# A change to a kernel

A Trainium2 kernel in Tile for eight cores. Each change is traced through the code before it is run; then its result is given, and at the end why.

## The inputs

From the reference program:

~~~python
D_MODEL = 1024
BATCH = 1
SEQ = 256
DEPTH = 2
HEAD_DIM = 64
BLOCK = 128
WINDOW = 128
A_Q_HEADS = 8
A_KV_HEADS = 2
A_GROUP = A_Q_HEADS // A_KV_HEADS
B_HEADS = 4
B_V_DIM = 2 * HEAD_DIM
D_FF = 2816
RMS_EPS = 1e-6
NEG_INF = -1e30
A_Q_COLS = A_Q_HEADS * HEAD_DIM
A_KV_COLS = A_KV_HEADS * HEAD_DIM
B_QK_COLS = B_HEADS * 2 * HEAD_DIM
B_V_COLS = B_HEADS * B_V_DIM
IN_COLS = A_Q_COLS + 2 * A_KV_COLS + 2 * B_QK_COLS + B_V_COLS
MIX_WIDTH = A_Q_COLS + B_V_COLS
SPLITS = list(np.cumsum([A_Q_COLS, A_KV_COLS, A_KV_COLS, B_QK_COLS, B_QK_COLS]))
kernel_name = "hybrid_swa_sink_diffattn_alibi_macaron"
_drawn_inputs = setup_float32
def setup_float32(seed: int = 0) -> dict:
    key = jax.random.key(0)
    ks = jax.random.split(key, 24)
    f32 = jnp.float32
    def nrm(k, shape, scale):
        return jax.random.normal(k, shape, f32) * scale
    def gain(k, shape):
        return 1.0 + 0.02 * jax.random.normal(k, shape, f32)
    return {
        "x": jax.random.normal(ks[0], (BATCH, SEQ, D_MODEL), f32),
        "ffn1_norm": gain(ks[1], (DEPTH, D_MODEL)),
        "ffn1_w_gate": nrm(ks[2], (DEPTH, D_MODEL, D_FF), D_MODEL ** -0.5),
        "ffn1_w_up": nrm(ks[3], (DEPTH, D_MODEL, D_FF), D_MODEL ** -0.5),
        "ffn1_w_down": nrm(ks[4], (DEPTH, D_FF, D_MODEL), D_FF ** -0.5),
        "mix_norm": gain(ks[5], (DEPTH, D_MODEL)),
        "w_in": nrm(ks[6], (DEPTH, D_MODEL, IN_COLS), D_MODEL ** -0.5),
        "sink": nrm(ks[7], (DEPTH, A_Q_HEADS), 0.5),
        "lam_q1": nrm(ks[8], (DEPTH, HEAD_DIM), 0.1),
        "lam_k1": nrm(ks[9], (DEPTH, HEAD_DIM), 0.1),
        "lam_q2": nrm(ks[10], (DEPTH, HEAD_DIM), 0.1),
        "lam_k2": nrm(ks[11], (DEPTH, HEAD_DIM), 0.1),
        "diff_subln": gain(ks[12], (DEPTH, B_V_DIM)),
        "w_out": nrm(ks[13], (DEPTH, MIX_WIDTH, D_MODEL), MIX_WIDTH ** -0.5),
        "ffn2_norm": gain(ks[14], (DEPTH, D_MODEL)),
        "ffn2_w_gate": nrm(ks[15], (DEPTH, D_MODEL, D_FF), D_MODEL ** -0.5),
        "ffn2_w_up": nrm(ks[16], (DEPTH, D_MODEL, D_FF), D_MODEL ** -0.5),
        "ffn2_w_down": nrm(ks[17], (DEPTH, D_FF, D_MODEL), D_FF ** -0.5),
        "final_norm": gain(ks[18], (D_MODEL,)),
    }
def setup_float32(seed=0):
    import zlib
    import numpy as np
    out = dict(_drawn_inputs(seed))
    spreads = {}
    factors = {'ffn1_norm': 4.012,
     'sink': 47.0,
     'lam_q1': 2.725,
     'diff_subln': 18.475,
     'ffn2_norm': 5.64,
     'final_norm': 8.422,
     'lam_k2': 4.095}
    for name, (base, spread) in spreads.items():
        noise = np.random.default_rng([zlib.crc32(name.encode()), seed]).standard_normal(out[name].shape)
        drawn = base * np.exp(spread * noise) if base else spread * noise
        out[name] = __import__('jax').numpy.asarray(drawn.astype(out[name].dtype))
    for name, factor in factors.items():
        out[name] = (out[name] * factor).astype(out[name].dtype)
    return out
def setup_inputs():
    return {k: jnp.asarray(v).astype(jnp.bfloat16) for k, v in setup_float32(0).items()}
~~~

## The kernel

This version passes the check below. Lines that stand in the diff are not repeated here, as marked.

~~~python
from contextlib import ExitStack
import numpy as np
import ml_dtypes
import concourse.bass as bass
from concourse import mybir
GROUPS = [list(range(8))]
M8 = ("core_a", "core_b", "hbm")
BF, F32, I32 = mybir.dt.bfloat16, mybir.dt.float32, mybir.dt.int32
ACT = mybir.ActivationFunctionType
OP = mybir.AluOpType
# ... lines 11 to 18 stand in the diff
    for n in ("ffn1", "ffn2"):
        spec[n + "_w_gate"] = (None, None, M8)
        spec[n + "_w_up"] = (None, None, M8)
        spec[n + "_w_down"] = (None, M8, None)
    return spec
def _tables():
    bf = ml_dtypes.bfloat16
    pos = np.array([r * 32 + h * 16 + t for h in range(2) for r in range(8) for t in range(16)])
    dist = np.abs(pos[:, None] - pos[None, :]).astype(np.float32)
    bias = np.zeros((8, 128, 4, 256), np.float32)
    for c in range(8):
        sa, sb = 2.0 ** (-(c + 1)), 2.0 ** (-2.0 * (c // 2 + 1))
        for h in range(2):
            d = dist[h * 128:(h + 1) * 128]
            bias[c, :, h] = np.where(d <= 128, -sa * d, -1e30)
            rows = d[(c % 2) * 64:(c % 2) * 64 + 64]
            bias[c, :, 2 + h] = -sb * np.concatenate([rows, rows])
# ... lines 36 to 45 stand in the diff
        self.n.append((eng, cost, fn, [d for d in deps if d is not None], rank, lag, rel))
        return len(self.n) - 1
    def run(self, t0=0.0):
        n = self.n
        users = [[] for _ in n]
        left = [len(x[3]) for x in n]
        for i, x in enumerate(n):
            for d in x[3]:
                users[d].append(i)
        ready = [x[6] for x in n]
        avail, free, order = {}, {}, []
        for i, x in enumerate(n):
            free.setdefault(x[0], 0.0)
            if left[i] == 0:
                avail.setdefault(x[0], []).append(i)
        while True:
            best = None
            for e, lst in avail.items():
                if lst:
                    t = max(free[e], min(ready[i] for i in lst))
                    if best is None or t < best[0]:
                        best = (t, e)
            if best is None:
                break
            t, e = best
            i = min((i for i in avail[e] if ready[i] <= t), key=lambda i: (n[i][4], i))
            avail[e].remove(i)
# ... lines 73 to 79 stand in the diff
                    avail.setdefault(n[u][0], []).append(u)
        assert len(order) == len(n)
        for t, i in order:
            n[i][2]()
def kernel(tc, ins, outs):
    nc = tc.nc
    out = outs[0]
    cst_np, bias_np = _tables()
    cst_d = nc.inline_tensor(cst_np, name="cst_tab")
    bias_d = nc.inline_tensor(bias_np, name="bias_tab")
    with ExitStack() as st:
        st.enter_context(tc.manual_schedule(engines={ENG.SP, ENG.PE, ENG.Activation, ENG.DVE}))
        wp = st.enter_context(tc.sbuf_pool(name="w", bufs=1))
# ... lines 93 to 99 stand in the diff
        nc.scalar.dma_start(out=cst[:], in_=cst_d[:])
        ident = cst[:, 0:128]
        sel = {0.5: cst[:, 128:144], 1.0: cst[:, 144:160]}
        pair = cst[:, 160:224]
        ones_d = cst[:, 224:352]
        ones_v = cst[:, 352:480]
        gains_r = [wp.tile([16, 128], BF, name="gains_r0"), wp.tile([40, 128], BF, name="gains_r1")]
        nc.scalar.dma_start(out=gains_r[0][:], in_=ins["ffn1_norm"].rearrange("l d -> (l d)").rearrange("(k p) -> k p", p=128))
        W = {}
        pending = []
        def dma(dst, src):
            return nc.sync.dma_start(out=dst, in_=src)
        def queue_ffn(l, nm):
            wg = wp.tile([128, 8, 352], BF, name=f"wg{l}{nm}")
            wu = wp.tile([128, 8, 352], BF, name=f"wu{l}{nm}")
            wd = wp.tile([128, 3, 1024], BF, name=f"wd{l}{nm}")
            for src, dst in ((nm + "_w_gate", wg), (nm + "_w_up", wu)):
                for k0 in range(0, 8, 2):
                    pending.append((0.55, dst[:, k0:k0 + 2, :],
                                    ins[src][l, k0 * 128:(k0 + 2) * 128, :].rearrange("(k p) f -> p k f", p=128)))
            for f, fw in enumerate(FW):
                pending.append((0.8, wd[0:fw, f, :], ins[nm + "_w_down"][l, f * 128:f * 128 + fw, :]))
            W[l, nm] = (wg, wu, wd)
        spid = nc.sync.partition_id()
        def queue_mix(l):
            wi = wp.tile([128, 8, 576], BF, name=f"wi{l}")
            src = ins["w_in"][l].rearrange("(k p) c -> p k c", p=128)
            for dst0, n, off in ((0, 64, spid * 64), (64, 64, 512 + (spid // 4) * 64),
                                 (128, 128, 768 + (spid // 2) * 128), (256, 128, 1280 + (spid // 2) * 128),
                                 (384, 64, 640 + (spid // 4) * 64), (448, 128, 1792 + (spid // 2) * 128)):
                for k0 in ((0, 4) if n == 128 else (0,)):
                    kn = 4 if n == 128 else 8
                    pending.append((0.73, wi[:, k0:k0 + kn, dst0:dst0 + n], src[:, k0:k0 + kn, bass.ds(off, n)]))
            wo = wp.tile([128, 2, 1024], BF, name=f"wo{l}")
            nc.gpsimd.memset(wo[64:128, 0, :], 0.0)
            pending.append((0.37, wo[0:64, 0, :], ins["w_out"][l, bass.ds(spid * 64, 64), :]))
            pending.append((0.8, wo[:, 1, :], ins["w_out"][l, bass.ds(512 + (spid // 2) * 128, 128), :]))
            W[l, "mix"] = (wi, wo)
        def load(budget, after=None):
            while pending and budget > 0:
                t, dst, src = pending.pop(0)
                budget -= t
                i = dma(dst, src)
                if after is not None:
                    tc.add_manual_dep(i.ins, after.ins.name,
                                      mybir.DependencyInfo(mybir.DependencyClass.Sync, mybir.DependencyReason.DATA),
                                      reason="load behind the send")
                    after = None
        queue_ffn(0, "ffn1")
        load(2.1)
        bias = wp.tile([128, 4, 256], BF, name="bias")
        sink_b = wp.tile([128, 2], BF, name="sink_b")
        lam_r = wp.tile([128, 4, 2, 64], BF, name="lam_r")
        subg_r = wp.tile([2, 128], BF, name="subg_r")
        small = [(0.8, bias[:], bias_d[bass.ds(spid, 1), :, :].rearrange("o p (a b) -> p (o a) b", a=4))]
        for l in range(2):
            small.append((0.1, sink_b[:, l:l + 1], ins["sink"][l, bass.ds(spid, 1)].partition_broadcast(128)))
        for i, n in enumerate(("lam_q1", "lam_k1", "lam_q2", "lam_k2")):
            small.append((0.2, lam_r[:, i, :, :], ins[n][:, :].partition_broadcast(128)))
        small.append((0.1, subg_r[:], ins["diff_subln"][:, :]))
        for r0, n, src in ((0, 16, "mix_norm"), (16, 16, "ffn2_norm"), (32, 8, "final_norm")):
            v = ins[src] if n == 8 else ins[src].rearrange("l d -> (l d)")
            small.append((0.1, gains_r[1][r0:r0 + n, :], v.rearrange("(k p) -> k p", p=128)))
        gains = wp.tile([128, 56], F32, name="gains")
        G_AT = [0, 16, 32, 8, 24, 40, 48]
        subg = wp.tile([128, 2], F32, name="subg")
        q_a, q_bd, o_a, o_b = [], [], [], []
        k_a = wp.tile([128, 2, 128], BF, name="k_a")
        k_b = wp.tile([128, 2, 128], BF, name="k_b")
        nc.gpsimd.memset(k_a[:], 0.0)
        for h in range(2):
            for lst, nm in ((q_a, "q_a"), (q_bd, "q_bd"), (o_a, "o_a"), (o_b, "o_b")):
                t = wp.tile([128, 128], BF, name=f"{nm}{h}")
                nc.gpsimd.memset(t[:], 0.0)
                lst.append(t)
        apid = nc.scalar.partition_id()
        vpid = nc.vector.partition_id()
        queue_mix(0)
        queue_ffn(0, "ffn2")
        queue_ffn(1, "ffn1")
        queue_mix(1)
        queue_ffn(1, "ffn2")
        P = Plan()
        mm = nc.tensor.matmul
        def psb(h, tag, nm, shape):
            return ps.tile(shape, F32, name=nm, tag=f"{tag}{h}")
        def a_cost(n):
# ... lines 187 to 249 stand in the diff
            S = {}
            get_rc = T["rc"]
            def own_mm():
                S["own"] = own = psb(h, "own", f"own{h}_{i}", [128, 512])
                rc = get_rc()
                for k in range(8):
                    mm(own[:, k * 16:(k + 1) * 16], lhsT=rc[0:kdim, k * 128:(k + 1) * 128], rhs=selm,
                       start=True, stop=True, skip_group_check=True)
            def add():
                S["x"] = xn = sb.tile([128, 128], F32, name=f"x{h}_{i}", tag=f"x{h}")
                if i == 0:
                    nc.vector.tensor_copy(xn[:], S["own"][:, 0:128])
                else:
                    nc.vector.tensor_tensor(xn[:], S["own"][:, 0:128], xres[h][:], OP.add)
                xres[h] = xn
            def square():
                S["sq"] = sb.tile([128, 128], BF, name=f"sq{h}_{i}", tag=f"sq{h}")
                nc.scalar.activation(S["sq"][:], S["x"][:], ACT.Square)
            def xg():
                S["xg"] = sb.tile([128, 8, 16], BF if last else F32, name=f"xg{h}_{i}", tag=f"xg{h}{last}")
                nc.vector.tensor_tensor(S["xg"][:], S["x"][:].rearrange("p (k t) -> p k t", k=8),
                                        gains[:, G_AT[i]:G_AT[i] + 8].unsqueeze(2).to_broadcast([128, 8, 16]), OP.mult)
            def ssq():
                for k in range(8):
                    sqk = S["sq"][:, k * 16:(k + 1) * 16]
                    if last:
# ... lines 276 to 335 stand in the diff
            wg, wu, wd = W[l, nm]
# ... lines 337 to 388 stand in the diff
            wi, _ = W[l, "mix"]
# ... lines 390 to 396 stand in the diff
                       T["ev"][:].rearrange("p r (k t) -> p k r t", k=8)[:, s])
# ... lines 398 to 430 stand in the diff
                    prev = P.op("PE", 0.26, qkm(j, part), [prev], rank)
                if j == 0:
                    res += [P.op("ACT", 0.2, ev_qa, [prev], rank), P.op("DVE", 0.2, ev_ka, [prev], rank)]
                elif j == 1:
                    res += [P.op("ACT", 0.3, ev_qb, [prev], rank)]
# ... lines 436 to 442 stand in the diff
            _, wo = W[l, "mix"]
            S = {}
# ... lines 445 to 537 stand in the diff
            for n, (t, dst, src) in enumerate(small):
                dma(dst, src)
                if n % 2:
# ... lines 541 to 558 stand in the diff
                        pr += proj(h, l, TS[h], cur[h], rank + h)
                for h in range(2):
                    r = rank + 2 + h
                    if nm == "mix":
                        y = attn(h, l, TS[h], pr, r)
# ... lines 564 to 569 stand in the diff
~~~

## The check

Each version is built for the chip and then run in the instruction-level simulator with its race detector on. The run must end, and the outputs must be finite and agree with the reference within bounds. A version can fail by a data race, a semaphore race, a deadlock, NaN or inf, wrong values, a read of memory that it has not written, or a refusal by the build. The simulator fills memory that was never written with NaN and refuses most reads of bytes that still belong to an earlier tile. Tile gives a tile its slot at its first write; tiles of one tag take their slots in the order in which the code first writes them, while other ready work may be reordered; a deadlock over slots is found when the kernel is built.

## Change 1, to the kernel above

~~~diff
--- before.py
+++ after.py
@@ -11,8 +11,8 @@
 AX = mybir.AxisListType
 ENG = mybir.EngineType
 EPS = 1e-6
-RSQRT_SEED = float(0x5F3759DF)
 LAM_INIT = [0.8 - 0.6 * float(np.exp(-0.3 * l)) for l in range(2)]
+NK = (257, 256)
 FW = (128, 128, 96)
 def input_shard_spec():
     spec = {"x": (None, M8, None)}
@@ -36,10 +36,11 @@
     eye = np.eye(128, dtype=np.float32)
     sel = np.tile(np.eye(16, dtype=np.float32), (8, 1))
     pair = np.tile(np.eye(64, dtype=np.float32), (2, 1))
-    cst = np.concatenate([eye, sel * 0.25, sel, pair, np.full((128, 128), 1 / 1024.0), np.full((128, 128), 1 / 128.0)], axis=1)
+    cst = np.concatenate([eye, sel * 0.5, sel, pair, np.full((128, 128), 1 / 1024.0), np.full((128, 128), 1 / 128.0)], axis=1)
     return cst.astype(bf), bias.reshape(8, 128, 1024).astype(bf)
 class Plan:
-    HOP = 0.15
+    HOP = 0.19
+    SELF = {"DVE": 0.12, "ACT": 0.15}
     def __init__(self):
         self.n = []
     def op(self, eng, cost, fn, deps=(), rank=0.0, lag=0.0, rel=0.0):
@@ -73,7 +74,7 @@
             free[e] = t + n[i][1]
             order.append((t, i))
             for u in users[i]:
-                hop = self.HOP if n[u][0] != e else 0.0
+                hop = self.HOP if n[u][0] != e else self.SELF.get(e, 0.0)
                 ready[u] = max(ready[u], t + n[i][1] + n[i][5] + hop)
                 left[u] -= 1
                 if left[u] == 0:
@@ -93,7 +94,7 @@
         sb = st.enter_context(tc.sbuf_pool(name="sb", bufs=2))
         ps = st.enter_context(tc.psum_pool(name="ps", bufs=1))
         pid = nc.partition_id()
-        nc.scalar.preload_act_table_set("exp_and_others")
+        nc.scalar.preload_act_table_set("natural_log_exp_and_others")
         xo = wp.tile([16, 2, 1024], BF, name="xo")
         nc.sync.dma_start(out=xo[:], in_=ins["x"][0].rearrange("(h t) d -> t h d", h=2))
         cst = wp.tile([128, cst_np.shape[1]], BF, name="cst")
@@ -187,63 +188,61 @@
             return 0.08 + 0.00083 * n
         def v_cost(n):
             return 0.07 + 0.00104 * n
-        def gains_mm(part):
+        def rows_to_cols(part):
+            n = (16, 40, 2)[part]
+            rows = (*gains_r, subg_r)[part]
+            S = {}
             def f():
-                n = 16 if part == 0 else 40
-                gp = psb(1, "own", f"gp{part}", [128, 512])
-                mm(gp[:, 0:n], lhsT=gains_r[part][:], rhs=ident[0:n, 0:n], start=True, stop=True)
-                nc.vector.tensor_copy(gains[:, 16 * part:16 * part + n], gp[:, 0:n])
+                S["p"] = psb(1, "own", f"gp{part}", [128, 512])
+                mm(S["p"][:, 0:n], lhsT=rows[:], rhs=ident[0:n, 0:n], start=True, stop=True)
+            def g():
+                if part < 2:
+                    nc.vector.tensor_copy(gains[:, 16 * part:16 * part + n], S["p"][:, 0:n])
+                else:
+                    for l in range(2):
+                        nc.vector.tensor_scalar(subg[:, l:l + 1], S["p"][:, l:l + 1], 1.0 - LAM_INIT[l], None, OP.mult)
+            return f, g
+        def transpose_rows(part, rank, **kw):
+            f, g = rows_to_cols(part)
+            return P.op("DVE", 0.2, g, [P.op("PE", 0.1, f, rank=rank, **kw)], rank)
+        gains0 = transpose_rows(0, -1)
+        cvec = []
+        lam_p = wp.tile([128, 2, 2, 64], F32, name="lam_p")
+        lam_s = wp.tile([128, 2, 2], F32, name="lam_s")
+        def setup_lam(i):
+            def f():
+                nc.vector.tensor_tensor(lam_p[:, i], lam_r[:, 2 * i], lam_r[:, 2 * i + 1], OP.mult)
+                nc.vector.tensor_reduce(lam_s[:, i], lam_p[:, i], AX.X, OP.add)
             return f
-        gains0 = P.op("DVE", 0.15, gains_mm(0), rank=-1)
-        nsink2, sink2, cvec = [], [], []
-        def setup_mix():
-            lam_p = wp.tile([128, 2, 2, 64], F32, name="lam_p")
-            lam_s = wp.tile([128, 2, 2], F32, name="lam_s")
-            nc.vector.tensor_tensor(lam_p[:, 0], lam_r[:, 0], lam_r[:, 1], OP.mult)
-            nc.vector.tensor_tensor(lam_p[:, 1], lam_r[:, 2], lam_r[:, 3], OP.mult)
-            nc.vector.tensor_reduce(lam_s[:], lam_p[:], AX.X, OP.add)
-            lam_e = wp.tile([128, 2, 2], F32, name="lam_e")
-            nc.scalar.activation(lam_e[:], lam_s[:], ACT.Exp)
-            for l in range(2):
-                s2 = wp.tile([128, 2], F32, name=f"s2{l}")
-                ns2 = wp.tile([128, 2], F32, name=f"ns2{l}")
-                nc.vector.memset(s2[:, 1:2], -1e30)
-                nc.vector.tensor_copy(s2[:, 0:1], sink_b[:, l:l + 1])
-                nc.vector.tensor_scalar(ns2[:], s2[:], -1.0, None, OP.mult)
-                cv = wp.tile([128, 2], F32, name=f"cv{l}")
+        def setup_exp():
+            nc.scalar.activation(lam_s[:], lam_s[:], ACT.Exp)
+        def setup_cv(l):
+            def f():
+                cv = wp.tile([128, 1], F32, name=f"cv{l}")
                 nc.vector.memset(cv[:], 1.0)
                 nl = wp.tile([128, 1], F32, name=f"nl{l}")
-                nc.vector.tensor_tensor(nl[:], lam_e[:, 1, l:l + 1], lam_e[:, 0, l:l + 1], OP.subtract)
-                nc.vector.tensor_scalar(cv[64:128, 1:2], nl[64:128, :], -LAM_INIT[l], None, OP.add)
-                sink2.append(s2)
-                nsink2.append(ns2)
+                nc.vector.tensor_tensor(nl[:], lam_s[:, 1, l:l + 1], lam_s[:, 0, l:l + 1], OP.subtract)
+                nc.vector.tensor_scalar(cv[64:128, :], nl[64:128, :], -LAM_INIT[l], None, OP.add)
                 cvec.append(cv)
-            gp2 = psb(1, "own", "gp2", [128, 512])
-            mm(gp2[:, 0:2], lhsT=subg_r[:], rhs=ident[0:2, 0:2], start=True, stop=True)
-            for l in range(2):
-                nc.vector.tensor_scalar(subg[:, l:l + 1], gp2[:, l:l + 1], 1.0 - LAM_INIT[l], None, OP.mult)
-        def rsqrt(out_ap, v, n, tag, nm, parts=128):
-            w = sb.tile([128, 4, n], F32, name=f"rq{nm}", tag=f"rq{tag}")[0:parts]
-            x, y, t = w[:, 0, :], w[:, 1, :], w[:, 2, :]
-            nc.vector.tensor_scalar(x, v, EPS, None, OP.add)
-            nc.vector.tensor_scalar(y.bitcast(I32), x.bitcast(I32), -0.5, RSQRT_SEED, OP.mult, OP.add)
-            for i in range(2):
-                nc.vector.tensor_tensor(t, y, y, OP.mult)
-                nc.vector.scalar_tensor_tensor(t, t, -0.5, x, OP.mult, OP.mult)
-                nc.vector.scalar_tensor_tensor(out_ap if i == 1 else y, t, 1.5, y, OP.add, OP.mult)
+            return f
+        eps_t = wp.tile([128, 1], F32, name="eps_t")
+        nc.vector.memset(eps_t[:], EPS)
+        def rsqrt(out_ap, v, parts=128):
+            nc.scalar.activation(out_ap, v, ACT.Ln, bias=eps_t[0:parts])
+            nc.scalar.activation(out_ap, out_ap, ACT.Exp, scale=-0.5)
         xres = [None, None]
         step = [0, 0]
         slot = [1.9]
-        def exchange(h, dst, src, pat, rank, deps, budget=None, **kw):
+        def exchange(h, dst, src, pat, rank, deps, gate, budget=None, **kw):
             def f():
                 with tc.collective(replica_groups=GROUPS, shared_outs=[dst()[:]], sems=1, stream=f"s{h}") as cc:
                     (r,) = cc.sems
                     inc = cc.remote_dma_broadcast_einops(dst()[:], src(), remote_sem=r, **pat)
                     cc.wait_inc(r, inc, acquire=[dst()[:]])
-                load(slot[0] if budget is None else budget, cc.last_trigger)
+                load(slot[0] if budget is None else budget, gate())
                 if kw.get("then"):
                     kw["then"]()
-            return P.op("X", 0.75, f, deps, rank, lag=0.75)
+            return P.op("X", 0.75, f, deps, rank, lag=0.72)
         def owner(h, T, prev, selm, kdim, rank, last=False, budget=None, then=None):
             i = step[h]
             step[h] += 1
@@ -276,60 +275,59 @@
                         mm(S["own"][0:16, 128:129], lhsT=sqk, rhs=ones_d[:, 0:1], start=(k == 0), stop=(k == 7), skip_group_check=True)
                     else:
                         mm(S["own"][:, 128:144], lhsT=ones_d, rhs=sqk, start=(k == 0), stop=(k == 7), skip_group_check=True)
-            n_own = P.op("PE", 0.22, own_mm, [prev], rank)
+            n_own = P.op("PE", 0.22, own_mm, [prev] + (own_free if (h, i) == (1, 1) else [gains0] if (h, i) == (1, 0) else []), rank)
             n_add = P.op("DVE", 0.2, add, [n_own], rank)
             n_sq = P.op("ACT", 0.2, square, [n_add], rank)
             n_xg = P.op("DVE", 0.2, xg, [n_add, gains0 if i in (0, 3) else gains1[0]], rank)
             n_ssq = P.op("PE", 0.22, ssq, [n_sq], rank)
             if last:
                 def trans():
-                    S["f"] = [psb(h, "y", f"f0{h}", [128, 512]), psb(h, "g", f"f1{h}", [128, 512])]
+                    S["fin"] = sb.tile([16, 1024], BF, name=f"fin{h}", tag=f"fin{h}", bufs=1)
+                    S["f"] = [psb(h, "x0", f"f0{h}", [128, 512]), psb(h, "x1", f"f1{h}", [128, 512])]
                     for k in range(8):
                         mm(S["f"][k // 4][0:16, (k % 4) * 128:(k % 4 + 1) * 128], lhsT=S["xg"][:, k, :], rhs=ident,
                            start=True, stop=True, skip_group_check=True)
                 def rs():
                     S["rs"] = sb.tile([16, 1], F32, name=f"rs{h}_{i}", tag=f"rsl{h}")
-                    rsqrt(S["rs"][:], S["own"][0:16, 128:129], 1, f"l{h}", f"{h}_{i}", parts=16)
+                    rsqrt(S["rs"][:], S["own"][0:16, 128:129], 16)
                 def ev0():
-                    S["fin"] = sb.tile([16, 1024], BF, name=f"fin{h}", tag=f"fin{h}", bufs=1)
                     nc.scalar.activation(S["fin"][:, 0:512], S["f"][0][0:16, :], ACT.Copy, scale=S["rs"][:])
                 def ev1():
                     nc.vector.tensor_scalar(S["fin"][:, 512:1024], S["f"][1][0:16, :], S["rs"][:], None, OP.mult)
                 n_tr = P.op("PE", 0.6, trans, [n_xg], rank)
-                n_rs = P.op("DVE", 0.6, rs, [n_ssq], rank)
+                n_rs = P.op("ACT", 0.4, rs, [n_ssq], rank)
                 n_e0 = P.op("ACT", 0.48, ev0, [n_rs, n_tr], rank)
-                n_e1 = P.op("DVE", 0.6, ev1, [n_rs, n_tr, n_e0], rank)
+                n_e1 = P.op("DVE", 0.6, ev1, [n_rs, n_tr], rank)
                 T["all"] = wp.tile([16, 8, 1024], BF, name=f"all{h}")
-                n_x = exchange(h, lambda: T["all"], lambda: S["fin"][:], {"repeat": "R p f -> S p R f"}, rank, [n_e0, n_e1])
+                n_x = exchange(h, lambda: T["all"], lambda: S["fin"][:], {"repeat": "R p f -> S p R f"}, rank, [n_e0, n_e1], lambda: None)
                 def store():
                     nc.sync.dma_start(out=out[0].rearrange("(r h t) d -> h t r d", r=8, h=2)[h], in_=T["all"][:])
                 return P.op("SP", 0.4, store, [n_x], rank)
             def rs():
                 S["rs"] = sb.tile([128, 16], F32, name=f"rs{h}_{i}", tag=f"rs{h}")
-                rsqrt(S["rs"][:], S["own"][:, 128:144], 16, h, f"{h}_{i}")
+                rsqrt(S["rs"][:], S["own"][:, 128:144])
             def mine():
                 S["mine"] = sb.tile([128, 8, 16], BF, name=f"mine{h}_{i}", tag=f"mine{h}")
-                nc.vector.tensor_tensor(S["mine"][:], S["xg"][:], S["rs"][:].unsqueeze(1).to_broadcast([128, 8, 16]), OP.mult)
+                S["gate"] = nc.vector.tensor_tensor(S["mine"][:], S["xg"][:], S["rs"][:].unsqueeze(1).to_broadcast([128, 8, 16]), OP.mult)
                 T["ev"] = sb.tile([128, 8, 128], BF, name=f"ev{h}_{i}", tag=f"ev{h}")
-            n_rs = P.op("DVE", 0.6, rs, [n_ssq], rank)
+            n_rs = P.op("ACT", 0.4, rs, [n_ssq], rank)
             n_mi = P.op("DVE", 0.2, mine, [n_rs, n_xg], rank)
             return exchange(h, lambda: T["ev"], lambda: S["mine"][:].rearrange("p k t -> p (k t)"),
-                            {"repeat": "R p f -> S p R f"}, rank, [n_mi], budget, then=then)
-        def scatter(h, T, y0, y1, rank):
+                            {"repeat": "R p f -> S p R f"}, rank, [n_mi], lambda: S["gate"], budget, then=then)
+        def scatter(h, T, y0, y1, rank, budget=None):
             i = step[h]
+            S = {}
             def e0():
-                T["ys"] = sb.tile([128, 1024], BF, name=f"ys{h}_{i}", tag=f"ys{h}")
-                nc.scalar.copy(T["ys"][:, 0:512], T["y"][0][:])
+                S["ys"] = sb.tile([128, 1024], BF, name=f"ys{h}_{i}", tag=f"ys{h}")
+                T["rcv"] = sb.tile([128, 1024], BF, name=f"rc{h}_{i}", tag=f"rc{h}")
+                nc.vector.tensor_copy(S["ys"][:, 0:512], T["y"][0][:])
             def e1():
-                nc.vector.tensor_copy(T["ys"][:, 512:768], T["y"][1][:, 0:256])
-            def e2():
-                nc.scalar.copy(T["ys"][:, 768:1024], T["y"][1][:, 256:512])
-                T["rcv"] = sb.tile([128, 1024], BF, name=f"rc{h}_{i}", tag=f"rc{h}")
-            n0 = P.op("ACT", 0.48, e0, [y0], rank)
-            n1 = P.op("DVE", 0.33, e1, [y1, n0], rank, lag=-0.0)
-            n2 = P.op("ACT", 0.28, e2, [y1, n0], rank)
+                S["gate"] = nc.scalar.copy(S["ys"][:, 512:1024], T["y"][1][:])
+            n0 = P.op("DVE", 0.6, e0, [y0], rank)
+            n1 = P.op("ACT", 0.48, e1, [y1], rank)
             T["rc"] = lambda: T["rcv"]
-            return exchange(h, lambda: T["rcv"], lambda: T["ys"][:], {"rearrange": "R (S t) f -> S (R t) f"}, rank, [n0, n1, n2])
+            return exchange(h, lambda: T["rcv"], lambda: S["ys"][:], {"rearrange": "R (S t) f -> S (R t) f"}, rank, [n0, n1],
+                            lambda: S["gate"], budget)
         def xk(T, k):
             return T["ev"][:, :, k * 16:(k + 1) * 16]
         def ffn(h, l, nm, T, prev, rank):
@@ -337,52 +335,55 @@
             S = {}
             def gu(which, w, f, part):
                 def fn():
-                    key = (which,)
-                    if f == 0 and part == 0:
-                        S[which] = psb(h, which, f"{which}{h}{l}{nm}", [128, 3, 128])
+                    if part == 0:
+                        S[which, f] = psb(h, f"x{f}", f"{which}{f}{h}{l}{nm}", [128, 128])
                     fw = FW[f]
                     for k in range(part * 4, part * 4 + 4):
-                        mm(S[which][0:fw, f, :], lhsT=w[:, k, f * 128:f * 128 + fw], rhs=xk(T, k), start=(k == 0), stop=(k == 7))
-                return fn
-            def tanh(f):
+                        mm(S[which, f][0:fw, :], lhsT=w[:, k, f * 128:f * 128 + fw], rhs=xk(T, k), start=(k == 0), stop=(k == 7))
+                return fn
+            def sig(f, stage):
                 def fn():
                     fw = FW[f]
-                    S["th", f] = sb.tile([128, 128], F32, name=f"th{h}{l}{nm}{f}", tag=f"th{h}{f}", bufs=1)
-                    nc.scalar.activation(S["th", f][0:fw], S["g"][0:fw, f, :], ACT.Tanh, scale=0.5)
-                return fn
-            def silu(f):
-                def fn():
-                    fw = FW[f]
-                    S["a", f] = sb.tile([128, 128], F32, name=f"a{h}{l}{nm}{f}", tag=f"a{h}{f}", bufs=1)
-                    nc.vector.scalar_tensor_tensor(S["a", f][0:fw], S["th", f][0:fw], 1.0, S["g"][0:fw, f, :], OP.add, OP.mult)
-                return fn
-            def mul(f):
-                def fn():
-                    fw = FW[f]
-                    S["h", f] = sb.tile([128, 128], BF, name=f"h{h}{l}{nm}{f}", tag=f"h{h}{f}")
-                    nc.vector.tensor_tensor(S["h", f][0:fw], S["u"][0:fw, f, :], S["a", f][0:fw], OP.mult)
+                    if stage == 0:
+                        S["e", f] = sb.tile([128, 128], F32, name=f"e{h}{l}{nm}{f}", tag=f"e{h}{f}", bufs=1)
+                        S["a", f] = sb.tile([128, 128], F32, name=f"a{h}{l}{nm}{f}", tag=f"a{h}{f}", bufs=1)
+                        S["h", f] = sb.tile([128, 128], BF, name=f"h{h}{l}{nm}{f}", tag=f"h{h}{f}")
+                    e, a = S["e", f][0:fw], S["a", f][0:fw]
+                    if stage == 0:
+                        nc.scalar.activation(e, S["g", f][0:fw, :], ACT.Exp, scale=-1.0)
+                    elif stage == 1:
+                        nc.vector.tensor_scalar(e, e, 1e18, None, OP.min)
+                    elif stage == 2:
+                        nc.scalar.activation(e, e, ACT.Ln, bias=1.0)
+                    elif stage == 3:
+                        nc.scalar.activation(e, e, ACT.Exp, scale=-1.0)
+                    elif stage == 4:
+                        nc.vector.tensor_tensor(a, S["g", f][0:fw, :], e, OP.mult)
+                    else:
+                        nc.vector.tensor_tensor(S["h", f][0:fw], S["u", f][0:fw, :], a, OP.mult)
                 return fn
             def down(n, f):
                 def fn():
                     if f == 0:
-                        T.setdefault("y", [None, None])[n] = psb(h, "yg"[n], f"y{n}{h}{l}{nm}", [128, 512])
+                        T.setdefault("y", [None, None])[n] = psb(h, f"x{n}", f"y{n}{h}{l}{nm}", [128, 512])
                     fw = FW[f]
                     mm(T["y"][n][:], lhsT=S["h", f][0:fw], rhs=wd[0:fw, f, n * 512:(n + 1) * 512], start=(f == 0), stop=(f == 2))
                 return fn
             act, hm = [], []
             for f in range(3):
                 for part in range(2):
-                    prev = P.op("PE", 0.26, gu("g", wg, f, part), [prev], rank)
-                t = P.op("ACT", 0.2, tanh(f), [prev], rank)
-                act.append(P.op("DVE", 0.2, silu(f), [t], rank))
+                    prev = P.op("PE", 0.24, gu("g", wg, f, part), [prev], rank)
+                t = prev
+                for stage, (e, c) in enumerate((("ACT", 0.16), ("DVE", 0.14), ("ACT", 0.2), ("ACT", 0.2), ("DVE", 0.2))):
+                    t = P.op(e, c, sig(f, stage), [t], rank)
+                act.append(t)
             for f in range(3):
                 for part in range(2):
-                    prev = P.op("PE", 0.26, gu("u", wu, f, part), [prev], rank)
-                hm.append(P.op("DVE", 0.2, mul(f), [prev, act[f]], rank))
+                    prev = P.op("PE", 0.24, gu("u", wu, f, part), [prev, act[f]], rank)
+                hm.append(P.op("DVE", 0.2, sig(f, 5), [prev], rank))
             d = {}
-            for n, f in ((0, 0), (0, 1), (1, 0), (0, 2), (1, 1), (1, 2)):
-                deps = [hm[f], prev] + ([act[2]] if n else [])
-                prev = d[n, f] = P.op("PE", 0.25, down(n, f), deps, rank)
+            for n, f in ((0, 0), (0, 1), (1, 0), (1, 1), (0, 2), (1, 2)):
+                prev = d[n, f] = P.op("PE", 0.24, down(n, f), [hm[f], prev, hm[n]], rank)
             return d[0, 2], d[1, 2]
         vs = [[None, None], [None, None]]
         def proj(h, l, T, prev, rank):
@@ -390,7 +391,7 @@
             S = {}
             def pack(c, cp):
                 def fn():
-                    if c == 0:
+                    if "xt" not in S:
                         S["xt"] = sb.tile([128, 8, 128], BF, name=f"xt{h}{l}", tag=f"xt{h}", bufs=1)
                     s = slice(c * 4, c * 4 + 4)
                     cp(S["xt"][:, s, :].rearrange("p k (r t) -> p k r t", r=8),
@@ -398,33 +399,33 @@
                 return fn
             def qkm(j, part):
                 def fn():
-                    if j == 0 and part == 0:
-                        S["qk"] = psb(h, "g", f"qk{h}{l}", [128, 3, 128])
+                    if part == 0:
+                        S["qk", j] = psb(h, f"x{j}", f"qk{j}{h}{l}", [128, 128])
                     for k in range(part * 4, part * 4 + 4):
-                        mm(S["qk"][:, j, :], lhsT=wi[:, k, j * 128:(j + 1) * 128], rhs=xk(T, k), start=(k == 0), stop=(k == 7))
+                        mm(S["qk", j][:], lhsT=wi[:, k, j * 128:(j + 1) * 128], rhs=xk(T, k), start=(k == 0), stop=(k == 7))
                 return fn
             def vm(part):
                 def fn():
                     if part == 0:
-                        S["vp"] = psb(h, "u", f"vp{h}{l}", [128, 512])
+                        S["vp"] = psb(h, "x0", f"vp{h}{l}", [128, 512])
                     for k in range(part * 4, part * 4 + 4):
                         mm(S["vp"][:, 0:192], lhsT=S["xt"][:, k, :], rhs=wi[:, k, 384:576], start=(k == 0), stop=(k == 7))
                 return fn
             def ev_qa():
-                nc.scalar.mul(q_a[h][0:64, :], S["qk"][0:64, 0, :], 0.125)
+                nc.scalar.mul(q_a[h][0:64, :], S["qk", 0][0:64, :], 0.125)
             def ev_ka():
-                nc.vector.tensor_copy(k_a[0:64, h, :], S["qk"][64:128, 0, :])
+                nc.vector.tensor_copy(k_a[0:64, h, :], S["qk", 0][64:128, :])
             def ev_qb():
                 for c in range(2):
                     r = slice(c * 64, (c + 1) * 64)
-                    nc.scalar.mul(q_bd[h][r, r], S["qk"][r, 1, bass.ds((apid % 2) * 64, 64)], 0.125)
+                    nc.scalar.mul(q_bd[h][r, r], S["qk", 1][r, bass.ds((apid % 2) * 64, 64)], 0.125)
             def ev_kb():
-                nc.vector.tensor_copy(k_b[:, h, :], S["qk"][:, 2, :])
+                nc.vector.tensor_copy(k_b[:, h, :], S["qk", 2][:])
             def ev_v():
                 vs[l][h] = sb.tile([128, 192], BF, name=f"v{h}{l}", tag=f"v{h}")
                 nc.vector.tensor_copy(vs[l][h][:], S["vp"][:, 0:192])
             p0 = P.op("DVE", 0.55, pack(0, nc.vector.tensor_copy), [prev], rank)
-            p1 = P.op("ACT", 0.5, pack(1, nc.scalar.copy), [prev, p0], rank, lag=0)
+            p1 = P.op("ACT", 0.5, pack(1, nc.scalar.copy), [prev], rank)
             res = []
             for j in range(3):
                 for part in range(2):
@@ -436,7 +437,7 @@
                 else:
                     res += [P.op("DVE", 0.2, ev_kb, [prev], rank)]
             for part in range(2):
-                prev = P.op("PE", 0.4, vm(part), [prev, p0, p1], rank)
+                prev = P.op("PE", 0.36, vm(part), [prev, p0, p1, res[0], res[1]], rank)
             res += [P.op("DVE", 0.26, ev_v, [prev], rank)]
             return res
         def attn(h, l, T, prevs, rank):
@@ -445,93 +446,94 @@
             def score(m):
                 def fn():
                     if m == 0:
-                        S["s"] = psb(h, "y", f"s{h}{l}", [128, 2, 256])
-                        S["sm"] = sb.tile([128, 6, 2], F32, name=f"sm{h}{l}", tag=f"sm{h}")
-                        S["e"] = sb.tile([128, 2, 256], BF, name=f"pe{h}{l}", tag=f"pe{h}")
+                        S["sm"] = sb.tile([128, 4, 2], F32, name=f"sm{h}{l}", tag=f"sm{h}")
                         S["da"] = sb.tile([128, 128], BF, name=f"da{h}{l}", tag=f"da{h}")
                         S["db"] = sb.tile([128, 64], BF, name=f"db{h}{l}", tag=f"db{h}")
+                    S["s", m] = s = psb(h, f"x{m + 1}", f"s{m}{h}{l}", [128, 512])
+                    S["e", m] = sb.tile([128, 257], BF, name=f"e{m}{h}{l}", tag=f"pe{m}{h}", bufs=1)
                     q, k = ((q_a, k_a), (q_bd, k_b))[m]
-                    mm(S["s"][:, m, :], lhsT=q[h][:], rhs=k[:].rearrange("p a b -> p (a b)"), start=True, stop=False)
-                    mm(S["s"][:, m, :], lhsT=ident, rhs=bias[:, 2 * m + h, :], start=False, stop=True)
+                    mm(s[:, 0:256], lhsT=q[h][:], rhs=k[:].rearrange("p a b -> p (a b)"), start=True, stop=False, skip_group_check=True)
+                    mm(s[:, 0:256], lhsT=ident, rhs=bias[:, 2 * m + h, :], start=False, stop=True, skip_group_check=True)
+                    if m == 0:
+                        mm(s[:, 256:257], lhsT=ident, rhs=sink_b[:, l:l + 1], start=True, stop=True, skip_group_check=True)
                 return fn
             def top(m):
                 def fn():
+                    nc.vector.tensor_reduce(S["sm"][:, 0, m:m + 1], S["s", m][:, 0:NK[m]], AX.X, OP.max, negate=True)
+                return fn
+            def expo(m):
+                def fn():
+                    nc.scalar.activation(S["e", m][:, 0:NK[m]], S["s", m][:, 0:NK[m]], ACT.Exp, bias=S["sm"][:, 0, m:m + 1],
+                                         accum_out=S["sm"][:, 1, m:m + 1])
+                return fn
+            def diag(m):
+                def fn():
                     sm = S["sm"]
-                    nc.vector.tensor_reduce(sm[:, 0, m:m + 1], S["s"][:, m, :], AX.X, OP.max, negate=True)
-                    nc.vector.tensor_tensor(sm[:, 1, m:m + 1], sm[:, 0, m:m + 1], nsink2[l][:, m:m + 1], OP.min)
-                return fn
-            def expo(m):
-                def fn():
-                    sm = S["sm"]
-                    nc.scalar.activation(S["e"][:, m, :], S["s"][:, m, :], ACT.Exp, bias=sm[:, 1, m:m + 1], accum_out=sm[:, 2, m:m + 1])
+                    nc.vector.reciprocal(sm[:, 2, m:m + 1], sm[:, 1, m:m + 1])
                     if m == 0:
-                        nc.scalar.activation(sm[:, 3, 0:1], sink2[l][:, 0:1], ACT.Exp, bias=sm[:, 1, 0:1])
-                return fn
-            def diag(m):
-                def fn():
-                    sm = S["sm"]
-                    if m == 0:
-                        nc.vector.tensor_tensor(sm[:, 2, 0:1], sm[:, 2, 0:1], sm[:, 3, 0:1], OP.add)
-                    nc.vector.reciprocal(sm[:, 4, m:m + 1], sm[:, 2, m:m + 1])
-                    if m == 0:
-                        nc.vector.tensor_scalar(S["da"][:], ident, sm[:, 4, 0:1], None, OP.mult)
+                        nc.vector.tensor_scalar(S["da"][:], ident, sm[:, 2, 0:1], None, OP.mult)
                     else:
-                        nc.vector.tensor_scalar(S["db"][:], pair, sm[:, 4, 1:2], cvec[l][:, 1:2], OP.mult, OP.mult)
+                        nc.vector.tensor_scalar(S["db"][:], pair, sm[:, 2, 1:2], cvec[l][:], OP.mult, OP.mult)
                 return fn
             def pt(b):
                 def fn():
-                    if b == 0:
-                        S["pt"] = psb(h, "u", f"pt{h}{l}", [128, 2, 192])
-                        S["pts"] = sb.tile([128, 2, 192], BF, name=f"pts{h}{l}", tag=f"pts{h}")
+                    S["pt", b] = p = psb(h, ("x0", "own")[b], f"pt{b}{h}{l}", [128, 512])
+                    S["pts", b] = sb.tile([128, 192], BF, name=f"pts{b}{h}{l}", tag=f"pts{b}{h}", bufs=1)
                     c = slice(b * 128, (b + 1) * 128)
-                    mm(S["pt"][:, b, 0:128], lhsT=S["e"][:, 0, c], rhs=S["da"][:], start=True, stop=True, skip_group_check=True)
-                    mm(S["pt"][:, b, 128:192], lhsT=S["e"][:, 1, c], rhs=S["db"][:], start=True, stop=True, skip_group_check=True)
+                    mm(p[:, 0:128], lhsT=S["e", 0][:, c], rhs=S["da"][:], start=True, stop=True, skip_group_check=True)
+                    mm(p[:, 128:192], lhsT=S["e", 1][:, c], rhs=S["db"][:], start=True, stop=True, skip_group_check=True)
                 return fn
             def ev_pt(b):
                 def fn():
-                    (nc.scalar.copy if b == 0 else nc.vector.tensor_copy)(S["pts"][:, b, :], S["pt"][:, b, :])
-                return fn
-            def pv():
-                S["o"] = o = psb(h, "own", f"o{h}{l}", [128, 512])
-                for c, r in ((slice(64, 192), slice(128, 192)), (slice(0, 128), slice(0, 128))):
+                    (nc.scalar.copy if b == 0 else nc.vector.tensor_copy)(S["pts", b][:], S["pt", b][:, 0:192])
+                return fn
+            def pv(m):
+                def fn():
+                    S["o", m] = o = psb(h, f"x{m + 1}", f"o{m}{h}{l}", [128, 512])
+                    c, r = ((slice(0, 128), slice(0, 128)), (slice(64, 192), slice(128, 192)))[m]
                     for b in range(2):
-                        mm(o[:, r], lhsT=vs[l][b][:, c], rhs=S["pts"][:, b, r], start=(b == 0), stop=(b == 1), skip_group_check=True)
+                        mm(o[:, 0:r.stop - r.start], lhsT=vs[l][b][:, c], rhs=S["pts", b][:, r], start=(b == 0), stop=(b == 1))
+                return fn
             def osq():
                 S["osq"] = sb.tile([128, 64], BF, name=f"osq{h}{l}", tag=f"osq{h}")
-                nc.scalar.activation(S["osq"][:], S["o"][:, 128:192], ACT.Square)
+                nc.scalar.activation(S["osq"][:], S["o", 1][:, 0:64], ACT.Square)
             def ev_oa():
-                nc.vector.tensor_copy(o_a[h][0:64, :], S["o"][0:64, 0:128])
+                nc.vector.tensor_copy(o_a[h][0:64, :], S["o", 0][0:64, 0:128])
             def oss():
-                mm(S["o"][:, 192:256], lhsT=ones_v, rhs=S["osq"][:], start=True, stop=True, skip_group_check=True)
+                S["os"] = psb(h, "x0", f"os{h}{l}", [128, 64])
+                mm(S["os"][:], lhsT=ones_v, rhs=S["osq"][:], start=True, stop=True)
             def ors():
-                r = sb.tile([128, 64], F32, name=f"ors{h}{l}", tag=f"ors{h}")
-                rsqrt(r[:], S["o"][:, 192:256], 64, f"o{h}", f"o{h}{l}")
-                nc.vector.scalar_tensor_tensor(o_b[h][:, bass.ds((vpid % 2) * 64, 64)], S["o"][:, 128:192], subg[:, l:l + 1], r[:], OP.mult, OP.mult)
+                S["ors"] = sb.tile([128, 64], F32, name=f"ors{h}{l}", tag=f"ors{h}")
+                rsqrt(S["ors"][:], S["os"][:])
+            def ev_ob():
+                nc.vector.scalar_tensor_tensor(o_b[h][:, bass.ds((vpid % 2) * 64, 64)], S["o", 1][:, 0:64], subg[:, l:l + 1], S["ors"][:], OP.mult, OP.mult)
             def outp(m, n):
                 def fn():
                     if m == 0:
-                        T.setdefault("y", [None, None])[n] = psb(h, "yg"[n], f"ym{n}{h}{l}", [128, 512])
+                        T.setdefault("y", [None, None])[n] = psb(h, ("x1", "own")[n], f"ym{n}{h}{l}", [128, 512])
                     mm(T["y"][n][:], lhsT=(o_a, o_b)[m][h][:], rhs=wo[:, m, n * 512:(n + 1) * 512], start=(m == 0), stop=(m == 1))
                 return fn
             ex, dg = [], []
             for m in range(2):
-                s = P.op("PE", 0.3, score(m), prevs, rank)
-                t = P.op("DVE", 0.42, top(m), [s, setup[0]], rank)
-                ex.append(P.op("ACT", 0.3 + 0.15 * (m == 0), expo(m), [t], rank))
+                s = P.op("PE", 0.25, score(m), prevs, rank)
+                t = P.op("DVE", 0.34, top(m), [s], rank)
+                ex.append(P.op("ACT", 0.3, expo(m), [t], rank))
             for m in range(2):
-                dg.append(P.op("DVE", 0.3, diag(m), [ex[m]], rank))
+                dg.append(P.op("DVE", 0.35, diag(m), [ex[m]] + setup, rank))
             pe = []
             for b in range(2):
-                p = P.op("PE", 0.15, pt(b), dg, rank)
-                pe.append(P.op("ACT" if b == 0 else "DVE", 0.26, ev_pt(b), [p], rank))
-            n_pv = P.op("PE", 0.3, pv, pe, rank)
-            n_sq = P.op("ACT", 0.12, osq, [n_pv], rank)
-            n_oa = P.op("DVE", 0.2, ev_oa, [n_pv], rank)
+                p = P.op("PE", 0.12, pt(b), dg, rank)
+                pe.append(P.op("ACT" if b == 0 else "DVE", 0.24, ev_pt(b), [p], rank))
+            n_ob = P.op("PE", 0.08, pv(1), pe, rank)
+            n_oa = P.op("PE", 0.12, pv(0), pe + [n_ob], rank)
+            n_sq = P.op("ACT", 0.12, osq, [n_ob], rank)
+            n_ea = P.op("DVE", 0.2, ev_oa, [n_oa], rank)
             n_ss = P.op("PE", 0.06, oss, [n_sq], rank)
-            n_rs = P.op("DVE", 0.95, ors, [n_ss], rank)
-            pr = [P.op("PE", 0.25, outp(0, n), [n_oa], rank) for n in range(2)]
-            y0 = P.op("PE", 0.25, outp(1, 0), [n_rs, pr[0]], rank)
-            y1 = P.op("PE", 0.25, outp(1, 1), [n_rs, pr[1], y0], rank)
+            n_rs = P.op("ACT", 0.42, ors, [n_ss], rank)
+            n_eb = P.op("DVE", 0.15, ev_ob, [n_rs], rank)
+            pr = [P.op("PE", 0.25, outp(0, n), [n_ea], rank) for n in range(2)]
+            y0 = P.op("PE", 0.25, outp(1, 0), [n_eb, pr[0]], rank)
+            y1 = P.op("PE", 0.25, outp(1, 1), [n_eb, pr[1], y0], rank)
             return y0, y1
         TS = [{}, {}]
         def small_loads():
@@ -541,18 +543,21 @@
                     load(0.1)
             load(4)
         cur = []
-        gains1, setup = [None], [None]
+        gains1, setup, own_free = [None], [], []
         for h in range(2):
             T = TS[h]
             T["rc"] = (lambda h: lambda: xo[:, h, :])(h)
             cur.append(owner(h, T, None, ident[0:16, 0:16], 16, h, budget=2.1, then=small_loads if h else None))
-        gains1[0] = P.op("DVE", 0.15, gains_mm(1), cur, 3, rel=12.0)
-        setup[0] = P.op("DVE", 2.0, setup_mix, cur + gains1, 3, rel=12.0)
+        gains1[0] = transpose_rows(1, 4.5, deps=cur, rel=9.0)
+        lam = [P.op("DVE", 0.3, setup_lam(i), cur, 7.5, rel=9.0) for i in range(2)]
+        lam = P.op("ACT", 0.1, setup_exp, lam, 7.5)
+        setup += [P.op("DVE", 0.3, setup_cv(l), [lam], 7.5) for l in range(2)]
+        setup.append(transpose_rows(2, 4.6, deps=cur + gains1, rel=9.0))
+        own_free += [gains1[0], setup[-1]]
         rank = 4
         for l in range(2):
             for nm in ("ffn1", "mix", "ffn2"):
                 last = l == 1 and nm == "ffn2"
-                ys = []
                 if nm == "mix":
                     pr = []
                     for h in range(2):
@@ -564,6 +569,7 @@
                     else:
                         y = ffn(h, l, nm, TS[h], cur[h], r)
                     x = scatter(h, TS[h], *y, r)
-                    cur[h] = owner(h, TS[h], x, sel[1.0 if nm == "mix" else 0.5], 128, r, last)
+                    cur[h] = owner(h, TS[h], x, sel[1.0 if nm == "mix" else 0.5], 128, r, last,
+                                   budget=(3.5, 6.0)[h] if nm == "ffn1" else None)
                 rank += 4
         P.run()
~~~

### Trace

1. Hunks in order.
- Constants: `RSQRT_SEED` removed, `NK = (257, 256)` added.
- Table: `sel * 0.25` becomes `sel * 0.5`. `Plan`: `HOP` 0.19 and same-engine hops, which change emission order only.
- ACT table preload now names `natural_log_exp_and_others`.
- Setup is split into `rows_to_cols`, `setup_lam`, `setup_exp` and `setup_cv`; `rsqrt` becomes Ln then Exp.
- `exchange` takes a `gate`; `owner` gets `own_free`/`gains0` deps; the final evictions move; `scatter` uses two copies.
- `ffn`: one PSUM tile per f on tags `x0..x2`, and a six-stage sigmoid.
- `proj`/`attn`: tags x0..x2 and own, with the sink as score column 256.
- Top level: load budgets and setup ops.

2. PSUM size. Old tags were own, y, g, u per half. New tags are own, x0, x1, x2 per half: 4 × 2 = 8 tags with `bufs=1`, each padded to a 2 KiB bank, so 8 of 8 banks. The widest tile is [128,512] F32 = 2048 bytes, and `s[:, 0:257]` needs 1028.

3. Can the one-slot tags deadlock in `ffn`? g,0 is written on x0; stages 0 and 4 read it. u,0 takes x0 and its PE op has `[prev, act[f]]`, where `act[f]` is stage 4. y0 takes x0 after u,0, whose reader is hm[0]; y1 takes x1 after u,1, whose reader is hm[1]. The deps `[hm[f], prev, hm[n]]` name exactly those. x2 keeps u,2, read by hm[2] before d[0,2]. The next round's g,0 follows the exchange, which follows e0 and e1, the y readers. Every reuse is emitted after the last read.

4. The same for mix. qk0, qk1, qk2 take x0, x1, x2. vp takes x0 and depends on `res[0], res[1]`, which are ev_qa and ev_ka. Scores take x1 and x2 after `prevs`, which holds ev_qb and ev_kb. pt0 takes x0 after ev_v (in `pr`); pt1 takes own after the owner's rs. o0 and o1 replace s0 and s1 after `pe`, which follows both expos. os replaces pt0 after pe[0]. ym0 replaces o0 on x1 with dep `n_ea`; ym1 replaces pt1 on own, read by pe[1], an ancestor of `n_ea`. The o1 reader ev_ob precedes y0, hence the next x2 tile.

5. own1 also carries gp0, gp1, gp2. gp0 is read by `gains0`, and (1,0) depends on `[gains0]`. gp1 depends on `cur`, past the reads of own(1,0). gp2 depends on `gains1`. Owner (1,1) depends on `own_free`, filled with both readers before that `owner` call. The old single function's order is thereby replaced by explicit edges.

6. Does the gate close a cycle? `load(..., gate())` ties a DMA on SP to mine, or to the ACT copy. Both are emitted before `f` runs, since n_mi and n1 are its deps, and S["gate"] is set there. The last exchange passes `lambda: None`, handled by `if after is not None`. The waits point only backwards in emission.

7. Are weights requested before use? ffn1 layer 0 has eight 0.55 pieces and three 0.8 pieces. `load(2.1)` pops four (gate), one first exchange pops four (up), the other three (down). Half 0 could begin down only after about twelve 0.24 PE ops, while half 1's first exchange follows half 0's closely. `small_loads` pops five mix pieces by its odd n, leaving 4 × 0.73 + 0.37 + 0.8 = 4.09; `load(4)` pops all six, as 4 − 3.29 = 0.71 is still positive before the last. Later, ffn2 layer 0 needs 6.8; two scatters pop four pieces each, and 3.5 then takes its three down pieces. The remaining 28.1 − 6.8 is covered: 3.8 + 9.5 + 7.6 + 7.6 by the end of ffn2 layer 0 exceeds 28.1.

8. Values of the FFN. The old path made (tanh(g/2)+1)·g = 2·silu, with 0.25. The new one makes exp(−ln(1+exp(−g))) = sigmoid, times g, times u, so 0.5 is the matching half residual. Inf? With gains near 5.64 and weights at 1024^−0.5, g has spread about 5.6; exp(40) is about 2e17, finite in F32, and the `OP.min` with 1e18 bounds Ln. Rows 96:128 of f=2 are never read: `fw` slices all accesses.

9. Sink. `mm(s[:, 256:257], lhsT=ident, rhs=sink_b[:, l:l + 1], start=True...)` follows the two score matmuls. The Trainium skill's PSUM page states that `first_mm` clears bits, not data, over the bank; columns 0:256 are already complete, so their sums stay. sink_b is [128,1] bf16, loaded in `small_loads` before half 1's first exchange ends. The reduce over 257 gives −max including the sink; `accum_out` includes the sink term; pt reads columns 0:256 only. For m = 1, NK is 256, so unwritten column 256 is untouched.

10. lam. lam_r slots are q1, k1, q2, k2; `setup_lam(i)` multiplies 2i by 2i+1. After the in-place Exp, nl = e2 − e1, less LAM_INIT, in rows 64:128; rows 0:64 are 1. `cvec` is appended in order: both ops share dep, rank and engine, so index decides. diag waits on `setup`, a list already filled when `attn` is built; subg's op is in it too, ahead of ev_ob.

11. rsqrt: exp(−0.5·ln(v+eps)), bias from `eps_t[0:parts]`, memset before the plan runs. `v` is PSUM and the output F32 SBUF, legal on ScalarE. The immediate `bias=1.0` is how the instruction accepts biases according to the ScalarE page; how the builder materializes 1.0 is not printed. The named set has exp and ln.

12. Renames. `xt` is created by whichever pack runs first; the packs write disjoint k halves. `fin` is created in `trans`, an ancestor of both evictions. `rcv` is created in e0, before the exchange. pv(1) writes [128,64], pv(0) [128,128]; ev_oa, osq and ev_ob read just those. VectorE products take at most one PSUM input each.

13. Same-bank access: e0 and e1 read different banks; osq and ev_oa now do too. ev_qa reads rows 0:64 and ev_ka 64:128 of one bank, different quadrants, which the PSUM page allows.

14. Weighing: no fault was found. The riskiest new access is the reuse of single-slot banks by u, y and vp; `[prev, act[f]]`, `hm[n]` and `res[0], res[1]` close it. The remaining risk is how the builder takes the new immediates. The forecast is a pass.

Verdict before the run: it passes the check (chance of passing: 83 in 100).

### Result

The version passed the check.

## Why change 1 passed

A near version deadlocked:

~~~text
concourse.bass_interp.DeadlockException: Deadlock detected!
Tile gp1_414 (needed by I-415, InstMatmult from kernel.py::197) is waiting for a slot of tag 'x21' of pool 'ps' (bufs=1); all of that tag's slots are held by g210ffn1_348.
If the tiles on a line above must be live at the same time, raise bufs= for their tag or give some of them another tag.
Core 0, ins I-417, InstMatmult from kernel.py::370 deadlocked waiting for instruction I-415, InstMatmult from kernel.py::197 to start in instruction I-417
Core 0, ins I-421, InstMatmult from kernel.py::370 deadlocked waiting for instruction I-417, InstMatmult from kernel.py::370 to start in instruction I-421
[cut]
~~~

From that version to this one:

~~~diff
--- before.py
+++ after.py
@@ -194,5 +194,5 @@
             S = {}
             def f():
-                S["p"] = psb(1, "x2", f"gp{part}", [128, 512])
+                S["p"] = psb(1, "own", f"gp{part}", [128, 512])
                 mm(S["p"][:, 0:n], lhsT=rows[:], rhs=ident[0:n, 0:n], start=True, stop=True)
             def g():
@@ -276,5 +276,5 @@
                     else:
                         mm(S["own"][:, 128:144], lhsT=ones_d, rhs=sqk, start=(k == 0), stop=(k == 7), skip_group_check=True)
-            n_own = P.op("PE", 0.22, own_mm, [prev], rank)
+            n_own = P.op("PE", 0.22, own_mm, [prev] + (own_free if (h, i) == (1, 1) else [gains0] if (h, i) == (1, 0) else []), rank)
             n_add = P.op("DVE", 0.2, add, [n_own], rank)
             n_sq = P.op("ACT", 0.2, square, [n_add], rank)
@@ -544,5 +544,5 @@
             load(4)
         cur = []
-        gains1, setup = [None], []
+        gains1, setup, own_free = [None], [], []
         for h in range(2):
             T = TS[h]
@@ -553,5 +553,6 @@
         lam = P.op("ACT", 0.1, setup_exp, lam, 7.5)
         setup += [P.op("DVE", 0.3, setup_cv(l), [lam], 7.5) for l in range(2)]
-        setup.append(transpose_rows(2, 7.5, deps=cur, rel=9.0))
+        setup.append(transpose_rows(2, 4.6, deps=cur + gains1, rel=9.0))
+        own_free += [gains1[0], setup[-1]]
         rank = 4
         for l in range(2):
~~~

The fragile place is the single-slot PSUM tag that the `gp0`, `gp1` and `gp2` tiles borrow. With `bufs=1`, a second tile of the tag can be written only after every reader of the first has finished.

The version that passes puts them on half 1's "own". The plan's dependencies fix the order of emission: `gp1` depends on `cur`, so the reads of owner (1,0)'s tile are emitted before it. `gp2` depends on `cur + gains1`, so the copy out of `gp1` is emitted before it. The added `own_free` in owner (1,1)'s `n_own` waits for both copies, and `[gains0]` covers `gp0` for owner (1,0). Each writer therefore comes after its predecessor's readers.

The near version took tag "x2", which the FFN also uses. Its `gp1` depended only on `cur`, with nothing tying it to the FFN tiles on that tag. The message names the holder, `g210ffn1_348` (gate slice 2, half 1, layer 0), with `gp1_414` waiting, and down matmuls I-417 and I-421 behind I-415. Likely a reader of that gate tile on ACT or DVE was emitted after `gp1` and stood behind `gp1`'s own copy or behind work needing those down matmuls; the message is cut before that link. That the slot was still held is in the message, and that a tile takes its slot at its first write is in the stated check; the edges are in the code.

On a chip. No chip run of this version is shown, and a pass in the simulator leaves that open.

The trace in hindsight. The forecast was right. One detail is false: step 9 calls `sink_b` [128,1], but the tile is [128,2] and the matmul reads a [128,1] slice of it; nothing turns on this. Step 5 decided it: it lists `gp0`, `gp1`, `gp2` and both owner tiles on half 1's own tag and closes each reuse with a named dependency, which is what the near version lacked. Steps 3 and 4 close the x-tags the same way. Step 7's sums hold on recount: 4.09 left after five pieces, 28.1 in total against 28.5 of budget. Its account of which scatter or owner pops which piece follows an order that the planner sets and that was not computed. Step 11 left the immediate `bias=1.0` open and step 14 the new immediates; the pass settles that the builder accepts them.

To carry over. When setup work borrows a one-slot PSUM tag from the main pipeline, check that each borrower waits for the previous tile's last reader, and that the next pipeline tile on that tag waits for the borrower's reader.
